# A change to a kernel

A Trainium2 kernel in raw Bass. Each change is traced through the code before it is run; then its result is given, and at the end why.

## The inputs

From the reference program:

~~~python
D_MODEL = 1024
BATCH = 1
SEQ = 256
DEPTH = 2
CHUNK = 64
N_META = 16
N_PAD = CHUNK - N_META
N_MIXERS = 2
RMS_EPS = 1e-6
L2_EPS = 1e-6
GDN_QK_HEADS = 8
GDN_V_HEADS = 16
GDN_HEAD_DIM = 128
GDN_CONV = 4
GDN_KEY_DIM = GDN_QK_HEADS * GDN_HEAD_DIM
GDN_VAL_DIM = GDN_V_HEADS * GDN_HEAD_DIM
GDN_QKV_DIM = 2 * GDN_KEY_DIM + GDN_VAL_DIM
GDN_IN = GDN_QKV_DIM + GDN_VAL_DIM + 2 * GDN_V_HEADS
ML_HEADS = 4
ML_QK_DIM = 128
ML_V_DIM = 256
ML_GATE_CAP = 15.0
ML_QK_TOT = ML_HEADS * ML_QK_DIM
ML_V_TOT = ML_HEADS * ML_V_DIM
ML_IN = 2 * ML_QK_TOT + 2 * ML_V_TOT + 2 * ML_HEADS
FFN_DIM = 2816
FFN_CONV = 3
N_GDN_LAYERS = (DEPTH + 1) // 2
N_ML_LAYERS = DEPTH // 2
CONV_WIDTH = 512
CONV_K = 3
SWA_HEADS = 8
SWA_KV_HEADS = 2
SWA_HEAD_DIM = 64
WINDOW = 128
SWA_BLOCK = 128
GLA_HEADS = 4
GLA_DK = 64
GLA_DV = 128
GLA_GATE_RANK = 16
GLA_GATE_TAU = 16.0
GLA_CHUNK = 64
MLA_HEADS = 4
MLA_Q_RANK = 256
MLA_KV_RANK = 128
MLA_NOPE = 64
MLA_ROPE = 32
MLA_V = 128
MLA_BLOCK = 128
def setup_inputs(seed=0):
    out = dict(first_inputs(seed))
    for name, value in second_inputs(seed + 1).items():
        if name != "x":
            out[name + "_2"] = value
    return out
def setup_inputs(seed=0):
    import zlib
    import numpy as np
    out = dict(_drawn_inputs(seed))
    spreads = {}
    factors = {'ev_sinks_2': 8.0,
     'od_gla_w_gate_2': 3.784,
     'od_gla_b_gate_2': 8.0,
     'od_gla_norm_g_2': 8.0,
     'od_mla_q_norm_g_2': 8.0,
     'od_mla_kv_norm_g_2': 8.0}
    for name, (base, spread) in spreads.items():
        noise = np.random.default_rng([zlib.crc32(name.encode()), seed]).standard_normal(out[name].shape)
        drawn = base * np.exp(spread * noise) if base else spread * noise
        out[name] = __import__('jax').numpy.asarray(drawn.astype(out[name].dtype))
    for name, factor in factors.items():
        out[name] = (out[name] * factor).astype(out[name].dtype)
    return out
~~~

## The kernel

This version passes the check below. Parts that the changes do not touch are left out, as marked.

~~~python
from contextlib import ExitStack
import numpy as np
import concourse.bass as bass
from concourse import mybir
from concourse.alu_op_type import AluOpType as ALU
F32 = mybir.dt.float32
F32R = mybir.dt.float32r
ACT = mybir.ActivationFunctionType
AX = mybir.AxisListType.X
P = 128
D = 1024
KC = D // P
N_META, SEQ = 16, 256
T1 = N_META + SEQ
T2 = SEQ
# ... lines 16 to 18 left out
GK, GV, GD = 8, 16, 128
CHUNKS = ((0, T1 % P), (T1 % P, P), (T1 % P + P, P))
NCH, HEAD_T = len(CHUNKS), T1 % P
LEVELS = [1 << s for s in range(1, HEAD_T.bit_length() - 1)]
NF = NCH - 1
GROWS = 48
# ... lines 25 to 30 left out
FF = 2816
FC = FF // P
# ... lines 33 to 35 left out
SLOTS = 4
AHEAD = 3
BLOCK = 8 * P
class Steps:
# ... lines 40 to 44 left out
    def mark(self, name):
        self.seen += 1
        base, turns = self.loop or (0, 1)
        self.table[name] = (base, self.seen, turns)
        return self.sem, 1
    def repeat(self, turns):
        return _Repeat(self, turns)
    def at(self, name, i=None):
        if not self.counted and name not in self.table:
            return self.sem, 1
        base, seen, turns = self.table[name]
        per_turn = self.table.get(("per turn", base), 0)
        if i is None:
            return self.sem, base + (turns - 1) * per_turn + seen
        return self.sem, i * per_turn + (base + seen)
# ... lines 60 to 64 left out
        self.base = s.seen
# ... lines 66 to 95 left out
          ("ev_in", "tiles", 18), ("ev_out", "wide", 8), ("up2", "tiles", 44), ("down2", "wide", 22),
          ("od_in", "tiles", 17), ("od_out", "wide", 8), ("up3", "tiles", 44), ("down3", "wide", 22)]
FIRST_BLOCK, _n = {}, 0
for _name, _kind, _count in PHASES:
    FIRST_BLOCK[_name] = _n
# ... lines 101 to 103 left out
def constants():
# ... lines 105 to 124 left out
    cols = np.arange(GROWS)[None]
# ... lines 126 to 142 left out
def lay_out(a):
# ... lines 144 to 148 left out
    def ffn(gate, up, down):
# ... lines 150 to 214 left out
    hs = np.concatenate([a["meta_tokens"], a["x"][0]], 0).T.reshape(KC, P, T1).transpose(1, 0, 2)
    return {name: np.ascontiguousarray(v) for name, v in dict(
        stream=stream, params=params, consts=constants(), mla=mla, hs=hs.reshape(P, -1)).items()}
SHAPES = dict(stream=(NBLOCKS, P, BLOCK), params=(P, NPARAM), consts=(P, NCONST), mla=(P, 2304),
              hs=(P, KC * T1))
def build(nc, stream, params, consts, mla, hs_in, out, table):
    ctx = ExitStack()
    def sb(name, shape):
        return ctx.enter_context(nc.sbuf_tensor(name, shape, F32))
    def sem(name):
        return ctx.enter_context(nc.semaphore(name))
    def shared(name, shape, other, other_shape):
        with nc.sbuf_tensor(name, shape, F32) as first:
            pass
        return first, ctx.enter_context(nc.sbuf_tensor(other, other_shape, F32R))
    raw = sb("raw", [P, SLOTS, BLOCK])
    whi = ctx.enter_context(nc.sbuf_tensor("whi", [P, SLOTS, BLOCK], F32R))
    wlo = ctx.enter_context(nc.sbuf_tensor("wlo", [P, SLOTS, BLOCK], F32R))
    par = sb("par", [P, NPARAM])
    con = sb("con", [P, NCONST])
    hs = sb("hs_sb", [P, KC, T1])
    xf, xs = shared("xf", [P, 2 * KC, T1], "xs", [P, 2 * KC, T1])
    y = sb("y", [P, KC, T1])
    sq = sb("sq", [P, KC, T1])
    rs, rsr = shared("rs", [P, 2, T1], "rsr", [P, 2, T1])
# ... lines 240 to 245 left out
    big, hf = shared("big", [P, 48, T1], "hf", [P, 48, T1])
    mix = sb("mix", [P, KC, T1])
    cv = sb("cv", [P, 8, T1])
    work = sb("work", [P, WORK])
    bank = [ctx.enter_context(nc.psum_tensor(f"bank{i}", [P, 512], F32)) for i in range(8)]
    def pv(name, k=0, n=1, rows=P):
        lo = AT[name][0] + k
        return par[0:rows, lo:lo + n]
# ... lines 254 to 256 left out
    ones, ident = cn("ones"), cn("ident")
# ... lines 258 to 260 left out
    block_loaded = [sem(f"block_loaded{s}") for s in range(SLOTS)]
# ... lines 262 to 264 left out
    bank_free = sem("bank_free")
# ... lines 266 to 268 left out
    def S(phase, engine):
        key = f"{phase}_{engine}"
        if key not in steps:
            steps[key] = Steps(sem(key), table, key)
        return steps[key]
    def sp_stream(sp):
        sp.dma_start(hs[:, :, :], hs_in.rearrange("p (c t) -> p c t", t=T1)).then_inc(hs_loaded, 16)
# ... lines 276 to 280 left out
        with sp.Fori(0, rounds - 1) as r:
            for s in range(SLOTS):
                sp.wait_ge(block_split, r * SLOTS + (s + 1))
                sp.dma_start(raw[:, s, :], stream[(r + 1) * SLOTS + s]).then_inc(block_loaded[s], 16)
        for n in range(rounds * SLOTS, NBLOCKS):
            sp.wait_ge(block_split, n - SLOTS + 1)
            sp.dma_start(raw[:, n % SLOTS, :], stream[n]).then_inc(block_loaded[n % SLOTS], 16)
    def split_hi(act, n, i=0):
        s = n % SLOTS
        act.wait_ge(block_loaded[s], i * (16 * 8 // SLOTS) + 16 * (n // SLOTS + 1))
        if n >= SLOTS:
            act.wait_ge(block_used, i * 8 + (n - SLOTS + 1))
        nc.scalar.activation(whi[:, s, :], raw[:, s, :], ACT.Copy).then_inc(hi_split, 1)
    def split_lo(dve, n, i=0):
        s = n % SLOTS
        dve.wait_ge(hi_split, i * 8 + (n + 1))
        nc.vector.tensor_tensor(wlo[:, s, :], raw[:, s, :], whi[:, s, :].bitcast(F32), ALU.subtract).then_inc(block_split, 1)
    def fourth(phase):
        return FIRST_BLOCK[phase] + AHEAD
    def split_all(engine, split, phase, lo=0, count=None):
        b0 = FIRST_BLOCK[phase] + AHEAD + lo
        n = min(count or COUNT[phase] - lo, NBLOCKS - b0)
        if n >= 16:
            with engine.Fori(0, n // 8) as i:
                for j in range(8):
                    split(engine, b0 + j, i)
        for j in range(n // 8 * 8 if n >= 16 else 0, n):
            split(engine, b0 + j)
    def three(out_, slot, c, hi, lo, start, stop):
        w = slice(c * P, (c + 1) * P)
        nc.tensor.matmul(out_, whi[:, slot, w], hi, start=start, stop=False)
        nc.tensor.matmul(out_, whi[:, slot, w], lo, start=False, stop=False)
# ... lines 313 to 319 stand in the diff
                w = slice(k * P, (k + 1) * P)
                pe.wait_ge(*S("norm", "act").at(f"{name}_hi{k}"))
                for j in range(AHEAD):
                    o, s = rhs_out(g0 + j, phase), (b0 + j) % SLOTS
# ... lines 324 to 337 stand in the diff
            g = g0 + j
# ... lines 339 to 345 stand in the diff
            with pe.Fori(0, turns) as i:
                for j in range(AHEAD, AHEAD + 8):
                    tile(j, i)
        for j in range(AHEAD + turns * 8, n):
            tile(j)
    def width(phase):
# ... lines 352 to 359 stand in the diff
        else:
            engine.wait_ge(block_used, used_after(phase))
# ... lines 362 to 368 stand in the diff
            lo = n + k if i is None else i * 8 + (n + k)
            pe.wait_ge(block_split, (0 if i is None else i * 8) + (b0 + k + 1))
            ready(pe, k, i)
            for m in range(8):
# ... lines 373 to 379 stand in the diff
        if n == 22:
            rows(0)
            with pe.Fori(0, 2) as i:
                for k in range(1, 9):
                    rows(k, i)
            for k in range(17, 22):
                rows(k)
        else:
            for k in range(n):
                rows(k)
    def pe_sum(pe, name, g, src, T):
        pe.wait_ge(bank_free, g + 1)
        for m in range(KC):
# ... lines 393 to 401 stand in the diff
        pe_sum(pe, name, g, lambda m: sq[:, m, :], T1)
    def pre_act(act, name, g, ready, meanwhile=lambda: None):
        for m in range(KC):
            ready(act, m)
            nc.scalar.activation(sq[:, m, :], hs[:, m, :], ACT.Square).then_inc(*S("norm", "act").mark(f"{name}_{m}"))
        meanwhile()
        act_scale(act, name, g, rs[:, 0, :], T1, D, eps_1)
        pre_act_hi(act, name)
    def pre_dve(dve, name, row):
        dve.wait_ge(*S("norm", "act").at(f"{name}_scale"))
        for m in range(KC):
            nc.vector.scalar_tensor_tensor(y[:, m, :], hs[:, m, :], pv("norm_w", row * KC + m), rs[:, 0, :],
                                           ALU.mult, ALU.mult).then_inc(*S("norm", "dve").mark(f"{name}_x{m}"))
        for m in range(KC):
            dve.wait_ge(*S("norm", "act").at(f"{name}_hi{m}"))
            nc.vector.tensor_tensor(xs[:, KC + m, :], y[:, m, :], xs[:, m, :].bitcast(F32), ALU.subtract
                                    ).then_inc(*S("norm", "dve").mark(f"{name}_lo{m}"))
    def pre_act_hi(act, name):
        for m in range(KC):
            act.wait_ge(*S("norm", "dve").at(f"{name}_x{m}"))
            nc.scalar.activation(xs[:, m, :], y[:, m, :], ACT.Copy).then_inc(*S("norm", "act").mark(f"{name}_hi{m}"))
    def mix_act(act, name, src, n, ready):
        ready(act)
        for k in range(n):
            nc.scalar.activation(hf[:, k, 0:src(k).shape[1]], src(k), ACT.Copy).then_inc(*S("norm", "act").mark(f"{name}_hi{k}"))
    def mix_dve(dve, name, src, n, ready):
        ready(dve)
        for k in range(n):
            T = src(k).shape[1]
            dve.wait_ge(*S("norm", "act").at(f"{name}_hi{k}"))
            nc.vector.tensor_tensor(hf[:, n + k, 0:T], src(k), hf[:, k, 0:T].bitcast(F32), ALU.subtract
                                    ).then_inc(*S("norm", "dve").mark(f"{name}_lo{k}"))
    FIRST_SUM = 3
    def keep_clock(pe, g, n, lo=0):
# ... lines 436 to 478 stand in the diff
        for m in range(AHEAD + 2, KC):
            scaled(m)
        dve.wait_ge(bank_free, 8 + g)
# ... lines 482 to 526 stand in the diff
            nc.vector.tensor_tensor(xs[:, KC + m, 0:T2], X(m), xs[:, m, 0:T2].bitcast(F32), ALU.subtract
                                    ).then_inc(*S("norm", "dve").mark(f"{name}_lo{m}"))
        for m in range(KC):
            add_y(dve, post, m)
            if m:
                lo(m - 1)
        lo(KC - 1)
        split_lo(dve, fourth("ev_in"))
    def last_act(act, post, name):
        for m in range(KC):
            act.wait_ge(*S("norm", "dve").at(f"{post}_h{m}"))
# ... lines 538 to 556 stand in the diff
                    ins.then_inc(*steps_.mark(f"{tag}_{tap}{a}"))
    CONV0, _c = {}, 0
    for name, n in (("gdn_in", 32), ("up0", 44), ("up1", 44), ("up2", 44), ("up3", 44)):
        CONV0[name] = _c
        _c += n
    def pairs(engine, pair, steps_=None):
        with ExitStack() as loop:
            i = loop.enter_context(engine.Fori(0, 5))
            if steps_:
                loop.enter_context(steps_.repeat(5))
# ... lines 567 to 570 left out
    def ffn_tiles(f, g0, j, i, base):
        t = 2 * j + base
        if f < 2:
            lo = AT[f"ffn{f}"][0]
            W = par[:, lo:lo + 176].rearrange("p (t k) -> p t k", k=4)
            w = [W[:, i * 8 + (t + a) if i is not None else t + a, :] for a in range(2)]
        else:
            w = [None] * 2
        return [(bank[(g0 + t + a) % 8], 2 * j + a, w[a]) for a in range(2)]
    TAIL = 4
    w_bias = head_v[:, 0:8]
    def ffn_act(act, f, g0):
        st, v, b0, c0 = S("ffn", "act"), S("ffn", "dve"), FIRST_BLOCK[f"up{f}"], CONV0[f"up{f}"]
        def pair(j, i, base):
            t, ii = base + 2 * j, 0 if i is None else i
            tiles = ffn_tiles(f, g0, j, i, base)
            split_hi(act, b0 + t + TAIL, ii)
            act.wait_ge(conv_taken, ii * 8 + (c0 + t + 2))
# ... lines 589 to 598 stand in the diff
                    wb = w_bias[:, 2 * j + a:2 * j + a + 1]
                    act.wait_ge(*v.at(f"u{f}_{base}_{j}{a}", i))
                    nc.scalar.activation(wb, tiles[a][0][:, T2:T2 + 1], ACT.Copy).then_inc(*st.mark(f"wb{f}_{base}_{j}{a}"))
                    if a == 0:
                        act.wait_ge(*st.at(f"wb{f}_{base}_{j}0", i))
                        nc.scalar.activation(cv[:, 2 * j, 0:T2], tiles[0][0][:, 0:T2], ACT.Silu, bias=wb).then_inc(*st.mark(f"silu{f}_{base}_{j}"))
                        split_hi(act, b0 + t + 1 + TAIL, ii)
        pairs(act, pair, st)
    def ffn_dve(dve, f, g0):
        st, a_, b0 = S("ffn", "dve"), S("ffn", "act"), FIRST_BLOCK[f"up{f}"]
        T = T1 if f < 2 else T2
        dve.wait_ge(*S("norm", "act").at(f"pre{2 * f + 1}_scale" if f < 2 else f"ln{2 * f - 4}v_scale"))
        def pair(j, i, base):
            t, ii = base + 2 * j, 0 if i is None else i
# ... lines 613 to 625 stand in the diff
                dve.wait_ge(*a_.at(f"wb{f}_{base}_{j}1", i))
                nc.vector.scalar_tensor_tensor(cv[:, 2 * j + 1, 0:T2], tiles[1][0][:, 0:T2], w_bias[:, 2 * j + 1:2 * j + 2], cv[:, 2 * j, 0:T2],
# ... lines 628 to 643 stand in the diff
            nc.gpsimd.tensor_copy(hi, h).then_inc(*st.mark(f"hi{f}_{base}_{j}"))
            pool.wait_ge(*st.at(f"hi{f}_{base}_{j}", i))
            nc.gpsimd.tensor_tensor(lo, h, hi.bitcast(F32), ALU.subtract).then_inc(conv_taken, 2)
        pairs(pool, pair, st)
    def ffn_ready(f):
        def ready(pe, k, i):
            c = 8 + CONV0[f"up{f}"] + 2 * (k + 1)
            pe.wait_ge(conv_taken, c if i is None else i * 16 + c)
        return ready
    G, _g = {}, 0
    for name, n in (("pre0", 1), ("gdn_g", 1), ("gdn_in", 32), ("gdn_out", 8), ("post0", 1), ("pre1", 1), ("up0", 44), ("down0", 8),
                    ("post1", 1), ("pre2", 1), ("ml_in", 13), ("ml_out", 8), ("post2", 1), ("pre3", 1), ("up1", 44),
                    ("down1", 8), ("post3", 1),
                    ("ev_in", 6), ("ev_out", 8), ("lm0", 1), ("lv0", 1), ("up2", 44), ("down2", 8), ("lm1", 1), ("lv1", 1),
                    ("od_in", 17), ("od_out", 8), ("lm2", 1), ("lv2", 1), ("up3", 44), ("down3", 8), ("lm3", 1), ("lv3", 1)):
        G[name] = _g
        _g += n
    def used_after(phase):
        return FIRST_BLOCK[phase] + COUNT[phase]
    at = lambda ap, c: ap[:, CHUNKS[c][0]:CHUNKS[c][0] + CHUNKS[c][1]]
# ... lines 664 to 668 left out
    FULL = slice(HEAD_T, T1)
# ... lines 670 to 689 left out
    c_tmp, st = early[:, 768:800], early[:, 800:804]
# ... lines 691 to 700 left out
    G_tok, bias, el, eG, gt = (tabs[:, NCH * GROWS + n * NCH * GV:NCH * GROWS + (n + 1) * NCH * GV] for n in range(5))
# ... lines 702 to 713 left out
        for n, (lo, m) in enumerate(cols):
# ... lines 715 to 720 left out
    def gdn_gates_act(act):
        g, a_ = G["gdn_g"], S("gdn", "act")
# ... lines 723 to 725 left out
        A(row_x, bank[g % 8][0:GROWS, 0:T1], ACT.Identity, bias=rows("gdn_dt"), scale=rows("gdn_sign")).then_inc(bank_free, 1)
        act.wait_ge(bank_free, 8 + g + 1)
        A(row_t, row_x, ACT.Abs).then_inc(*a_.mark("abs"))
        A(rows("gdn_a_log"), rows("gdn_a_log"), ACT.Exp).then_inc(*a_.mark("ea"))
        act.wait_ge(*a_.at("abs"))
        A(row_t, row_t, ACT.Exp, scale=-1.0).then_inc(*a_.mark("e"))
        act.wait_ge(*a_.at("e"))
        A(row_t, row_t, ACT.Ln, bias=1.0).then_inc(*a_.mark("softplus"))
# ... lines 734 to 736 left out
    def gdn_gates_dve(dve):
        v, a_ = S("gdn", "dve"), S("gdn", "act")
        dve.wait_ge(*a_.at("softplus"))
        nc.vector.scalar_tensor_tensor(row_t, row_x, 0.0, row_t, ALU.max, ALU.add).then_inc(*v.mark("sp"))
        dve.wait_ge(*v.at("sp"))
        nc.vector.tensor_scalar(row_t, row_t, pv("gdn_a_log", rows=GROWS), -1.0, ALU.mult, ALU.mult).then_inc(*v.mark("rows"))
    def gdn_squares_pool(pool):
        pl, c0 = S("gdn", "pool"), CONV0["gdn_in"]
        pool.wait_ge(*S("gates", "pe").at("gdn0"))
        for t in range(2 * GK):
            pool.wait_ge(conv_taken, 8 + c0 + t + 1)
            dst = (y, sq)[t // GK][:, t % GK, :]
            nc.gpsimd.tensor_tensor(dst, big[:, t, :], big[:, t, :], ALU.mult).then_inc(*pl.mark(f"sq{t}"))
    def gdn_in_tiles(j, i):
        lo = AT["gdn_conv"][0]
        W = par[:, lo:lo + 128].rearrange("p (t k) -> p t k", k=4)
        return [(bank[(G["gdn_in"] + 2 * j + a) % 8], 2 * j + a, W[:, i * 8 + (2 * j + a), :]) for a in range(2)]
    def gdn_in_dve(dve):
        st_, g0, b0 = S("gin", "dve"), G["gdn_in"], FIRST_BLOCK["gdn_in"]
        dve.wait_ge(bank_free, 8 + g0)
# ... lines 757 to 761 left out
    def gdn_in_act(act):
        st_, g0, b0, c0 = S("gin", "act"), G["gdn_in"], FIRST_BLOCK["gdn_in"], CONV0["gdn_in"]
        with act.Fori(0, 4) as i, st_.repeat(4):
            for j in range(4):
# ... lines 766 to 771 left out
                act.wait_ge(bank_free, i * 8 + (8 + g0 + 2 * j + 2))
                for a in range(2):
                    nc.scalar.activation(big[:, i * 8 + (2 * j + a), :], cv[:, 2 * j + a, :], ACT.Silu).then_inc(conv_taken, 1)
# ... lines 775 to 788 left out
    def gdn_pe(pe):
        m, v, a_, pl = S("gdn", "pe"), S("gdn", "dve"), S("gdn", "act"), S("gdn", "pool")
        mm, tr = nc.tensor.matmul, nc.tensor.transpose
        first = lambda c: slice(CHUNKS[c][0], CHUNKS[c][0] + P)
# ... lines 793 to 798 left out
        for k in range(GK):
            pe.wait_ge(*pl.at(f"sq{GK + k}"))
# ... lines 801 to 807 left out
        for c, (lo, n) in enumerate(CHUNKS):
# ... lines 809 to 849 left out
        for k in range(GK):
# ... lines 851 to 859 left out
            if k > 1:
                pe.wait_ge(*a_.at(f"D{k - 2}"))
# ... lines 862 to 876 left out
            if k == 1:
                pe.wait_ge(*v.at("st"))
                pe.wait_ge(*a_.at("ckk"))
                mm(bank[2][:, 256:258], cn("later"), st[:, 0:2], start=True, stop=True).then_inc(*m.mark("cH"))
# ... lines 881 to 926 left out
        last.then_inc(*m.mark("cv"))
# ... lines 928 to 1041 left out
        def squares(g, heads):
            for h in heads:
                pe.wait_ge(*a_.at(f"sq{h}"))
# ... lines 1045 to 1081 left out
    def gdn_act(act):
        m, v, a_, pl = S("gdn", "pe"), S("gdn", "dve"), S("gdn", "act"), S("gdn", "pool")
# ... lines 1084 to 1091 left out
        A(rk_row, bank[7][0:GROWS, 0:T1], ACT.Ln, bias=con_eps[0:GROWS, 0:1]).then_inc(*a_.mark("rk_ln"))
        act.wait_ge(*a_.at("rk_ln"))
        A(rk_row, rk_row, ACT.Exp, scale=-0.5).then_inc(*a_.mark("rk"))
# ... lines 1095 to 1100 left out
        A(eg_row, bank[1][0:GROWS, 0:T1], ACT.Exp).then_inc(*a_.mark("eg"))
        A(eG, bank[6][:, 144:192], ACT.Exp).then_inc(*a_.mark("eG"))
        A(gt, bank[6][:, 192:240], ACT.Exp).then_inc(*a_.mark("gt"))
# ... lines 1104 to 1106 left out
        A(el, el, ACT.Exp).then_inc(*a_.mark("el"))
# ... lines 1108 to 1258 left out
        m, v, a_, pl = S("gdn", "pe"), S("gdn", "dve"), S("gdn", "act"), S("gdn", "pool")
# ... lines 1260 to 1424 left out
        nc.vector.tensor_tensor(hf[:, 16 + k, :], big[:, 32 + k, :], hf[:, k, :].bitcast(F32), ALU.subtract).then_inc(*S("norm", "dve").mark(f"gdn_lo{k}"))
# ... lines 1426 to 1429 left out
        m, v, a_, pl = S("gdn", "pe"), S("gdn", "dve"), S("gdn", "act"), S("gdn", "pool")
# ... lines 1431 to 1485 left out
    VB = [(ML_D, ML_E)] + [(ML_A, ML_B)] * (MH - 1)
# ... lines 1487 to 1496 left out
        A(f_row, f_row, ACT.Identity, bias=pv("ml_fb", rows=MH)).then_inc(*s.mark("fb"))
        A(i_row, i_row, ACT.Identity, bias=pv("ml_ib", rows=MH)).then_inc(*s.mark("ib"))
        act.wait_ge(*s.at("fb"))
        A(f_row, f_row, ACT.Tanh, scale=1.0 / GATE_CAP).then_inc(*s.mark("tf"))
        act.wait_ge(*s.at("ib"))
        A(i_row, i_row, ACT.Tanh, scale=1.0 / GATE_CAP).then_inc(*s.mark("i"))
# ... lines 1503 to 1506 left out
        A(s_row, s_row, ACT.Exp, scale=-GATE_CAP).then_inc(*s.mark("ef"))
        act.wait_ge(*s.at("ef"))
        A(s_row, s_row, ACT.Ln, bias=1.0).then_inc(*s.mark("lf"))
        split(2)
    def scan(dve, s, tag, src, other, op, T, meanwhile=lambda n: None):
        step, n = 1, 0
        while step < T:
# ... lines 1514 to 1517 left out
            src, other = other, src
# ... lines 1519 to 1532 left out
        s, a_ = S("ml", "dve"), S("ml", "act")
# ... lines 1534 to 1561 left out
        a_ = S("ml", "act")
# ... lines 1563 to 1566 left out
        b0 = FIRST_BLOCK["ml_in"]
# ... lines 1568 to 1590 left out
        for b, (lo, n) in enumerate(JB):
# ... lines 1592 to 1594 left out
        m, v, a_ = S("ml", "pe"), S("ml", "dve"), S("ml", "act")
# ... lines 1596 to 1601 left out
        for b, (lo, n) in enumerate(JB):
# ... lines 1603 to 1605 left out
        m, v, a_ = S("ml", "pe"), S("ml", "dve"), S("ml", "act")
# ... lines 1607 to 1619 left out
        m, v, a_, pl = S("ml", "pe"), S("ml", "dve"), S("ml", "act"), S("ml", "pool")
# ... lines 1621 to 1632 left out
        m, a_ = S("ml", "pe"), S("ml", "act")
# ... lines 1634 to 1663 left out
    def ml_act(act):
        m, v, a_ = S("ml", "pe"), S("ml", "dve"), S("ml", "act")
# ... lines 1666 to 1675 left out
        def values(h):
            for d in range(2):
                act.wait_ge(*m.at(f"vt{h}{d}"))
                bk = VB[h][d]
# ... lines 1680 to 1691 left out
        def scale(h):
# ... lines 1693 to 1724 left out
        m, v, a_ = S("ml", "pe"), S("ml", "dve"), S("ml", "act")
# ... lines 1726 to 1806 left out
    def ln_src(name):
        def src(m):
# ... lines 1809 to 1816 left out
        name, g, a_ = f"ln{n}", G[f"lm{n}"], S("norm", "act")
# ... lines 1818 to 1830 left out
    def ln_dve(dve, n, which, layer, phase, wide, split):
        name, g = f"ln{n}", G[f"lm{n}"]
        st, a_ = S("norm", "dve"), S("norm", "act")
# ... lines 1834 to 1872 left out
    def residual_dve(dve, n, which, layer):
        st = S("norm", "dve")
# ... lines 1875 to 1884 left out
    def ev_in_act(act):
        g0, b0 = G["ev_in"], FIRST_BLOCK["ev_in"]
# ... lines 1887 to 1891 left out
    def od_in_act(act):
        g0, b0, a_, v = G["od_in"], FIRST_BLOCK["od_in"], S("od", "act"), S("od", "dve")
        for t, (fn, scale) in enumerate(OD_KINDS):
            bk, wb = bank[(g0 + t) % 8], w_bias[:, t % 8:t % 8 + 1]
# ... lines 1896 to 1900 left out
    def od_in_dve(dve):
        g0, b0, v = G["od_in"], FIRST_BLOCK["od_in"], S("od", "dve")
# ... lines 1903 to 1923 left out
        m, v, a_ = S(ph, "pe"), S(ph, "dve"), S(ph, "act")
        mm = nc.tensor.matmul
# ... lines 1926 to 1954 left out
    def attn_act(act, ph, U, sink, slot, meanwhile=lambda n: None):
        m, v, a_ = S(ph, "pe"), S(ph, "dve"), S(ph, "act")
# ... lines 1957 to 1976 left out
    def attn_dve(dve, ph, U, scale, mask, sink, meanwhile=lambda n: None):
        m, v, a_ = S(ph, "pe"), S(ph, "dve"), S(ph, "act")
# ... lines 1979 to 2092 left out
        v, m, a_ = S("swa", "dve"), S("swa", "pe"), S("swa", "act")
        A = nc.scalar.activation
        b0 = FIRST_BLOCK["ev_in"]
# ... lines 2096 to 2145 left out
    def even_dve(dve):
        v, m, a_, e = S("swa", "dve"), S("swa", "pe"), S("swa", "act"), S("ev", "dve")
        ts, stt, tt = nc.vector.tensor_scalar, nc.vector.scalar_tensor_tensor, nc.vector.tensor_tensor
        b0 = FIRST_BLOCK["ev_in"]
# ... lines 2150 to 2161 left out
        def taps(t):
# ... lines 2163 to 2166 left out
            for tap in (1, 2):
                dve.wait_ge(*v.at(f"z{t}_{tap - 1}"))
                stt(o[:, tap:], z[:, 0:T2 - tap], w[tap], o[:, tap:], ALU.mult, ALU.add).then_inc(*v.mark(f"z{t}_{tap}"))
        def masked(j):
# ... lines 2171 to 2178 left out
            for b in range(2):
                stt(pr[:, b * per:(b + 1) * per, :], bank[SCORE_BANKS[j][b]][:, :].rearrange("p (u w) -> p u w", u=per), 64 ** -0.5, mk,
                    ALU.mult, ALU.add).then_inc(*v.mark(f"s{j}_{b}"))
# ... lines 2182 to 2188 left out
        def weights(j):
# ... lines 2190 to 2196 left out
            tt(sm, sm, es, ALU.add).then_inc(*v.mark(f"sd{j}"))
# ... lines 2198 to 2201 left out
        def low(k):
            dve.wait_ge(*S("norm", "act").at(f"ev_hi{k}"))
            tt(hf[:, 8 + k, 0:T2], mix[:, k, 0:T2], hf[:, k, 0:T2].bitcast(F32), ALU.subtract).then_inc(*S("norm", "dve").mark(f"ev_lo{k}"))
# ... lines 2205 to 2244 left out
        mm = nc.tensor.matmul
# ... lines 2246 to 2265 left out
    def gla_keys_act(act, parts):
        A, v, a_ = nc.scalar.activation, S("gla", "dve"), S("gla", "act")
        for part in parts:
            if part == 0:
                act.wait_ge(*v.at("dq"))
                A(QG, QG, ACT.Exp).then_inc(*a_.mark("qg"))
            act.wait_ge(*v.at(f"k{part}"))
            if part < PH:
                A(KG[part], KG[part], ACT.Exp, scale=-1.0).then_inc(*a_.mark(f"k{part}"))
            else:
                A(KP[part - PH], KP[part - PH], ACT.Exp, scale=-1.0).then_inc(*a_.mark(f"k{part}a"))
                A(QP[part - PH], QP[part - PH], ACT.Exp).then_inc(*a_.mark(f"k{part}"))
# ... lines 2278 to 2300 left out
    def odd_pe(pe):
        m, v, a_ = S("gla", "pe"), S("gla", "dve"), S("gla", "act")
        mm = nc.tensor.matmul
# ... lines 2304 to 2307 left out
        pe.wait_ge(*S("mla", "act").at("sq"))
        for t in range(2):
            last = mm(bank[3][:, 0:T2], ones, csq[t], start=(t == 0), stop=(t == 1))
        last = mm(bank[4][:, 0:T2], ones, csq[2], start=True, stop=True)
# ... lines 2312 to 2324 left out
        for h in range(4):
            pe.wait_ge(*a_.at(f"sq{h}"))
            mm(bank[3 + h][:, 0:T2], ones, gs[h], start=True, stop=True).then_inc(*m.mark(f"ss{h}"))
    def odd_act(act):
        m, a_ = S("gla", "pe"), S("gla", "act")
# ... lines 2330 to 2333 left out
        last.then_inc(*S("mla", "act").mark("sq"))
        act.wait_ge(*m.at("gate"))
        for t in range(2):
            A(LA[:, t, :], bank[0][:, t * T2:(t + 1) * T2], ACT.Identity, bias=pv("gla_b", t)).then_inc(*a_.mark(f"x{t}"))
# ... lines 2338 to 2340 left out
        A(LB, LB, ACT.Exp, scale=-1.0).then_inc(*a_.mark("e"))
        act.wait_ge(*a_.at("e"))
        A(LB, LB, ACT.Ln, bias=1.0).then_inc(*a_.mark("ln"))
# ... lines 2344 to 2348 left out
        for h in range(4):
            act.wait_ge(*m.at(f"o{h}"))
            A(gs[h], bank[(0, 1, 2, 7)[h]][:, 0:T2], ACT.Square).then_inc(*a_.mark(f"sq{h}"))
        for h in range(4):
            act.wait_ge(*m.at(f"ss{h}"))
            A(gs[h], bank[3 + h][:, 0:T2], ACT.Ln, scale=1.0 / 128, bias=eps_1).then_inc(*a_.mark(f"l{h}"))
        for h in range(4):
            act.wait_ge(*a_.at(f"l{h}"))
            A(gs[h], gs[h], ACT.Exp, scale=-0.5).then_inc(*a_.mark(f"r{h}"))
    def odd_dve(dve):
        m, v, a_, pl = S("gla", "pe"), S("gla", "dve"), S("gla", "act"), S("gla", "pool")
# ... lines 2360 to 2364 left out
        stt(LA, LB, -1.0 / 16, LA, ALU.mult, ALU.add).then_inc(*v.mark("la"))
# ... lines 2366 to 2386 left out
        for h in range(4):
            dve.wait_ge(*v.at(f"y{h}"))
            stt(mix[:, h, 0:T2], go[h], pv("gla_norm"), big[:, 8 + h, 0:T2], ALU.mult, ALU.mult).then_inc(*v.mark(f"o{h}"))
    def odd_pool(pool):
        a_, pl = S("gla", "act"), S("gla", "pool")
# ... lines 2392 to 2413 left out
        m, v, a_ = S("mla", "pe"), S("mla", "dve"), S("mla", "act")
        mm = nc.tensor.matmul
# ... lines 2416 to 2438 left out
    def mla_norm_act(act):
        m, a_ = S("mla", "pe"), S("mla", "act")
        A = nc.scalar.activation
        act.wait_ge(*m.at("ss"))
        for n, name in enumerate(("q", "kv")):
            A(crs[n], bank[3 + n][:, 0:T2], ACT.Ln, scale=1.0 / (256, 128)[n], bias=eps_1).then_inc(*a_.mark(f"l{name}"))
        for n, name in enumerate(("q", "kv")):
            act.wait_ge(*a_.at(f"l{name}"))
            A(crs[n], crs[n], ACT.Exp, scale=-0.5).then_inc(*a_.mark(f"r{name}"))
    def mla_act(act):
        m, a_ = S("mla", "pe"), S("mla", "act")
# ... lines 2450 to 2457 left out
    def mla_norm_dve(dve):
        v, a_ = S("mla", "dve"), S("mla", "act")
        stt, tt = nc.vector.scalar_tensor_tensor, nc.vector.tensor_tensor
        dve.wait_ge(*a_.at("rkv"))
        for t in range(2):
            stt(cq[t], big[:, 12 + t, 0:T2], pv("mla_qn", t), crs[0], ALU.mult, ALU.mult).then_inc(*v.mark(f"cq{t}"))
        stt(ckv, big[:, 14, 0:T2], pv("mla_kvn"), crs[1], ALU.mult, ALU.mult).then_inc(*v.mark("ckv"))
# ... lines 2465 to 2468 left out
        for h in range(4):
            tt(krot[h][64:96], krr[64:96], tmp96[64:96], ALU.add).then_inc(*v.mark(f"kr{h + 2}"))
    def mla_dve(dve):
# ... lines 2472 to 2474 left out
        for h in range(4):
            bk = bank[(0, 5, 6, 7)[h]]
            dve.wait_ge(*m.at(f"q{h}"))
            tt(qrot[h], bk[0:96, 0:T2], cos, ALU.mult).then_inc(*v.mark(f"qa{h}"))
            dve.wait_ge(*v.at(f"q{h - 1}" if h else "kr5"))
            tt(tmp96, bk[0:96, T2:2 * T2], sin, ALU.mult).then_inc(*v.mark(f"qb{h}"))
            dve.wait_ge(*v.at(f"qb{h}"))
            tt(qrot[h], qrot[h], tmp96, ALU.add).then_inc(*v.mark(f"q{h}"))
# ... lines 2483 to 2490 left out
    eps_1 = con_eps[:, 0:1]
# ... lines 2492 to 2507 left out
    def _(pool):
        nc.gpsimd.memset(con_eps[:, 2:3], LN_EPS).then_inc(*S("init", "pool").mark("epsln"))
        nc.gpsimd.memset(con_eps[:, 0:1], RMS_EPS).then_inc(*S("init", "pool").mark("eps"))
# ... lines 2511 to 2585 left out
    def _(dve):
        nc.vector.memset(rs[:, 0, 0:1], 0.0).then_inc(bank_free, 8)
        nc.vector.memset(rs[:, 1, 0:1], 0.0).then_inc(conv_taken, 8)
# ... lines 2589 to 2609 left out
        split_all(dve, split_lo, "down1", 1, COUNT["down1"] - 2)
        post_dve(dve, "post3", G["post3"], 7, lambda: split_lo(dve, used_after("down1") + AHEAD - 1))
        last_dve(dve, "post3", "b2")
        split_all(dve, split_lo, "ev_in", 1, EV_FIRST)
# ... lines 2614 to 2624 left out
        ln_dve(dve, 2, "ln_mix", 1, 'up3', "od_out", lambda: split_lo(dve, used_after("od_out") + AHEAD - 1))
        ffn_dve(dve, 3, G["up3"])
        residual_dve(dve, 2, "ln_mix", 1)
        split_all(dve, split_lo, "down3", 1)
        ln_dve(dve, 3, "ln_ffn", 1, None, "down3", lambda: split_lo(dve, used_after("down3") + AHEAD - 1))
        residual_dve(dve, 3, "ln_ffn", 1)
    @block.tensor
    def _(pe):
        pe.wait_ge(loaded, 32)
        pre_pe(pe, "pre0", G["pre0"])
# ... lines 2635 to 2641 stand in the diff
        pe_tiles(pe, "up0", G["up0"], "pre1", None, in_wave("pre1"))
        pe_wide(pe, "down0", G["down0"], ffn_ready(0))
        post_pe(pe, "post1", G["post1"])
        pe_tiles(pe, "ml_in", G["ml_in"], "pre2", ML_FIRST, in_wave("pre2"))
        ml_pe(pe)
        pe_wide(pe, "ml_out", G["ml_out"], mix_ready("ml"), ml_banks_read)
        post_pe(pe, "post2", G["post2"])
        pe_tiles(pe, "up1", G["up1"], "pre3", None, in_wave("pre3"))
        pe_wide(pe, "down1", G["down1"], ffn_ready(1))
        post_pe(pe, "post3", G["post3"])
        pe_tiles(pe, "ev_in", G["ev_in"], "b2", EV_FIRST)
# ... lines 2653 to 2682 left out
~~~

## The check

Each version is built for the chip and then run in the instruction-level simulator with its race detector on. The run must end, and the outputs must be finite and agree with the reference within bounds. A version can fail by a data race, a semaphore race, a deadlock, NaN or inf, wrong values, a read of memory that it has not written, or a refusal by the build. The simulator fills memory that was never written with NaN and refuses most reads of bytes that still belong to an earlier tile.

## Change 1, to the kernel above

~~~diff
--- before.py
+++ after.py
@@ -313,7 +313,7 @@
         return nc.tensor.matmul(out_, wlo[:, slot, w], hi, start=False, stop=stop)
     def pe_tiles(pe, phase, g0, name, count=None, meanwhile=lambda k: None):
         b0, n = FIRST_BLOCK[phase], count or COUNT[phase]
-        T = width(phase)
+        T = cols(phase)
         mm = nc.tensor.matmul
         for k in range(KC + 1):
             if k < KC:
@@ -324,14 +324,14 @@
                     if k == 0:
                         pe.wait_ge(block_split, b0 + j + 1)
                         pe.wait_ge(bank_free, g0 + j + 1)
-                    mm(o, whi[:, s, w], xs[:, k, 0:T], start=(k == 0), stop=False)
-                    mm(o, wlo[:, s, w], xs[:, k, 0:T], start=False, stop=False)
+                    mm(o, whi[:, s, w], xs[:, k, T], start=(k == 0), stop=False)
+                    mm(o, wlo[:, s, w], xs[:, k, T], start=False, stop=False)
             if k:
                 meanwhile(k - 1)
                 w = slice((k - 1) * P, k * P)
                 pe.wait_ge(*S("norm", "dve").at(f"{name}_lo{k - 1}"))
                 for j in range(AHEAD):
-                    last = mm(rhs_out(g0 + j, phase), whi[:, (b0 + j) % SLOTS, w], xs[:, KC + k - 1, 0:T], start=False, stop=(k == KC))
+                    last = mm(rhs_out(g0 + j, phase), whi[:, (b0 + j) % SLOTS, w], xs[:, KC + k - 1, T], start=False, stop=(k == KC))
                     if k == KC:
                         last.then_inc(block_used, 1)
         def tile(j, i=0):
@@ -339,7 +339,7 @@
             pe.wait_ge(block_split, i * 8 + (b0 + j + 1))
             pe.wait_ge(bank_free, i * 8 + (g + 1))
             for k in range(KC):
-                last = three(rhs_out(g, phase), (b0 + j) % SLOTS, k, xs[:, k, 0:T], xs[:, KC + k, 0:T], k == 0, k == KC - 1)
+                last = three(rhs_out(g, phase), (b0 + j) % SLOTS, k, xs[:, k, T], xs[:, KC + k, T], k == 0, k == KC - 1)
             last.then_inc(block_used, 1)
         turns = (n - AHEAD) // 8
         if turns:
@@ -352,8 +352,16 @@
         if FIRST_BLOCK[phase] < FIRST_BLOCK["ev_in"]:
             return T1
         return TB if phase in ("up2", "od_in", "up3") else T2
+    CONV_HALO = 2
+    FIRST_TOKEN = {"ml_out": N_META - CONV_HALO, "up1": N_META - CONV_HALO, "down1": N_META}
+    POST_FIRST = {"post0": 0, "post1": 0, "post2": FIRST_TOKEN["ml_out"], "post3": FIRST_TOKEN["down1"]}
+    PRE_FIRST = {"pre1": 0, "pre2": 0, "pre3": FIRST_TOKEN["up1"]}
+    FFN_FIRST = (0, FIRST_TOKEN["up1"], 0, 0)
+    FFN_OUT = (0, FIRST_TOKEN["down1"], 0, 0)
+    def cols(phase):
+        return slice(FIRST_TOKEN.get(phase, 0), width(phase))
     def rhs_out(g, phase):
-        return bank[g % 8][:, 0:width(phase)]
+        return bank[g % 8][:, cols(phase)]
     def wide_done(engine, phase, m):
         if m < 7:
             engine.wait_ge(*S("wide", "pe").at(f"{phase}_m{m}"))
@@ -362,7 +370,7 @@
     ML_HALF = 24
     def pe_wide(pe, phase, g0, ready, bank_ready=lambda pe, b: None):
         b0, n = FIRST_BLOCK[phase], COUNT[phase]
-        T = T1 if b0 < FIRST_BLOCK["ev_in"] else T2
+        T = cols(phase)
         up = ML_HALF if phase == "ml_out" else 0
         def rows(k, i=None):
             at = k if i is None else i * 8 + k
@@ -373,7 +381,7 @@
                 if k == 0 and i is None:
                     pe.wait_ge(bank_free, g0 + m + 1)
                     bank_ready(pe, (g0 + m) % 8)
-                last = three(rhs_out(g0 + m, phase), (b0 + k) % SLOTS, m, hf[:, up + at, 0:T], hf[:, up + lo, 0:T], k == 0, k == n - 1)
+                last = three(rhs_out(g0 + m, phase), (b0 + k) % SLOTS, m, hf[:, up + at, T], hf[:, up + lo, T], k == 0, k == n - 1)
                 if i is None and k == n - 1 and m < 7:
                     last.then_inc(*S("wide", "pe").mark(f"{phase}_m{m}"))
             last.then_inc(block_used, 1)
@@ -393,9 +401,9 @@
             pe.wait_ge(*S("norm", "act").at(f"{name}_{m}"))
             last = nc.tensor.matmul(bank[g % 8][:, 0:T], ones, src(m), start=(m == 0), stop=(m == KC - 1))
         last.then_inc(*S("norm", "pe").mark(name))
-    def act_scale(act, name, g, dst, T, count, eps):
+    def act_scale(act, name, g, dst, T, count, eps, lo=0):
         act.wait_ge(*S("norm", "pe").at(name))
-        nc.scalar.activation(dst, bank[g % 8][:, 0:T], ACT.Ln, bias=eps, scale=1.0 / count).then_inc(bank_free, 1)
+        nc.scalar.activation(dst, bank[g % 8][:, lo:T], ACT.Ln, bias=eps, scale=1.0 / count).then_inc(bank_free, 1)
         act.wait_ge(bank_free, 8 + g + 1)
         nc.scalar.activation(dst, dst, ACT.Exp, scale=-0.5).then_inc(*S("norm", "act").mark(f"{name}_scale"))
     def pre_pe(pe, name, g):
@@ -436,43 +444,45 @@
         pe.wait_ge(bank_free, g + 1)
         for _ in range(n):
             nc.tensor.matmul(bank[g % 8][:, 0:T2], hf[:, lo, 0:P], hf[:, lo + 1, 0:T2], start=True, stop=True)
-    def sums_pe(pe, name, src, g, parts, T):
+    def sums_pe(pe, name, src, g, parts, T, lo=0):
         for m, first, last_one in parts:
             if first:
                 pe.wait_ge(bank_free, g + 1)
             who, mark, ap = src(m)
             pe.wait_ge(*S("norm", who).at(mark))
-            last = nc.tensor.matmul(bank[g % 8][:, 0:T], ones, ap, start=first, stop=last_one)
+            last = nc.tensor.matmul(bank[g % 8][:, lo:T], ones, ap, start=first, stop=last_one)
         if last_one:
             last.then_inc(*S("norm", "pe").mark(name))
     def post_src(name):
+        lo = POST_FIRST[name]
         def src(m):
-            return ("dve", f"{name}_sum{FIRST_SUM - 1}", sq[:, 0, :]) if m == 0 else ("act", f"{name}_{m}", sq[:, m, :])
+            return ("dve", f"{name}_sum{FIRST_SUM - 1}", sq[:, 0, lo:T1]) if m == 0 else ("act", f"{name}_{m}", sq[:, m, lo:T1])
         return src
     def post_pe(pe, name, g):
         sums_pe(pe, name, post_src(name), g, ((3, True, False), (4, False, False), (0, False, False), (5, False, False),
-                                              (6, False, False), (7, False, True)), T1)
+                                              (6, False, False), (7, False, True)), T1, POST_FIRST[name])
         keep_clock(pe, g + 1, 16, ML_HALF if name == "post2" else 0)
     def post_act(act, name, g, phase):
+        lo = POST_FIRST[name]
         for m in range(KC):
             wide_done(act, phase, m)
-            nc.scalar.activation(sq[:, m, :], bank[(g - 8 + m) % 8][:, 0:T1], ACT.Square).then_inc(*S("norm", "act").mark(f"{name}_{m}"))
+            nc.scalar.activation(sq[:, m, lo:T1], bank[(g - 8 + m) % 8][:, lo:T1], ACT.Square).then_inc(*S("norm", "act").mark(f"{name}_{m}"))
         split_hi(act, used_after(phase) + AHEAD - 1)
         act.wait_ge(*S("norm", "pe").at(name))
-        nc.scalar.activation(rs[:, 1, :], bank[g % 8][:, 0:T1], ACT.Ln, bias=eps_1, scale=1.0 / D).then_inc(*S("norm", "act").mark(f"{name}_ln"))
+        nc.scalar.activation(rs[:, 1, lo:T1], bank[g % 8][:, lo:T1], ACT.Ln, bias=eps_1, scale=1.0 / D).then_inc(*S("norm", "act").mark(f"{name}_ln"))
         act.wait_ge(*S("norm", "act").at(f"{name}_ln"))
-        nc.scalar.activation(rs[:, 1, :], rs[:, 1, :], ACT.Exp, scale=-0.5).then_inc(*S("norm", "act").mark(f"{name}_scale"))
+        nc.scalar.activation(rs[:, 1, lo:T1], rs[:, 1, lo:T1], ACT.Exp, scale=-0.5).then_inc(*S("norm", "act").mark(f"{name}_scale"))
     def post_dve(dve, name, g, row, split):
-        v = S("norm", "dve")
+        v, lo = S("norm", "dve"), POST_FIRST[name]
         def scaled(m):
             dve.wait_ge(*S("norm", "act").at(f"{name}_{m}"))
-            nc.vector.tensor_scalar(y[:, m, :], bank[(g - 8 + m) % 8][:, 0:T1], pv("norm_w", row * KC + m), None, ALU.mult).then_inc(bank_free, 1)
+            nc.vector.tensor_scalar(y[:, m, lo:T1], bank[(g - 8 + m) % 8][:, lo:T1], pv("norm_w", row * KC + m), None, ALU.mult).then_inc(bank_free, 1)
         scaled(0)
         for m in range(1, FIRST_SUM):
             dve.wait_ge(*S("norm", "act").at(f"{name}_{m}"))
             if m > 1:
                 dve.wait_ge(*v.at(f"{name}_sum{m - 1}"))
-            nc.vector.tensor_tensor(sq[:, 0, :], sq[:, 0, :], sq[:, m, :], ALU.add).then_inc(*v.mark(f"{name}_sum{m}"))
+            nc.vector.tensor_tensor(sq[:, 0, lo:T1], sq[:, 0, lo:T1], sq[:, m, lo:T1], ALU.add).then_inc(*v.mark(f"{name}_sum{m}"))
         for m in range(1, AHEAD + 2):
             scaled(m)
         split()
@@ -482,45 +492,47 @@
         dve.wait_ge(*S("norm", "act").at(f"{name}_scale"))
         nc.vector.memset(w_bias[:, 0:1], 0.0).then_inc(bank_free, 1)
     def add_y(dve, name, m):
-        v = S("norm", "dve")
-        nc.vector.tensor_tensor(y[:, m, :], y[:, m, :], rs[:, 1, :], ALU.mult).then_inc(*v.mark(f"{name}_y{m}"))
+        v, t = S("norm", "dve"), slice(POST_FIRST[name], T1)
+        nc.vector.tensor_tensor(y[:, m, t], y[:, m, t], rs[:, 1, t], ALU.mult).then_inc(*v.mark(f"{name}_y{m}"))
         dve.wait_ge(*v.at(f"{name}_y{m}"))
-        nc.vector.tensor_tensor(hs[:, m, :], hs[:, m, :], y[:, m, :], ALU.add).then_inc(*v.mark(f"{name}_h{m}"))
-    def pair_sum(dve, name, m, T):
+        nc.vector.tensor_tensor(hs[:, m, t], hs[:, m, t], y[:, m, t], ALU.add).then_inc(*v.mark(f"{name}_h{m}"))
+    def pair_sum(dve, name, m, T, lo=0):
         v = S("norm", "dve")
         dve.wait_ge(*S("norm", "act").at(f"{name}_{m}"))
-        nc.vector.tensor_tensor(sq[:, m, 0:T], sq[:, m - 1, 0:T], sq[:, m, 0:T], ALU.add).then_inc(*v.mark(f"{name}_pair{m}"))
-    def pairs_in_wave(pe, name, g, T):
+        nc.vector.tensor_tensor(sq[:, m, lo:T], sq[:, m - 1, lo:T], sq[:, m, lo:T], ALU.add).then_inc(*v.mark(f"{name}_pair{m}"))
+    def pairs_in_wave(pe, name, g, T, lo=0):
         def src(m):
-            return "dve", f"{name}_pair{m}", sq[:, m, 0:T]
+            return "dve", f"{name}_pair{m}", sq[:, m, lo:T]
         def meanwhile(k):
             if k % 2 == 0 and k:
-                sums_pe(pe, name, src, g, ((k - 1, k == 2, False),), T)
+                sums_pe(pe, name, src, g, ((k - 1, k == 2, False),), T, lo)
             if k == KC - 1:
-                sums_pe(pe, name, src, g, ((KC - 1, False, True),), T)
+                sums_pe(pe, name, src, g, ((KC - 1, False, True),), T, lo)
         return meanwhile
     def next_dve(dve, post, name, row, phase):
+        t = slice(PRE_FIRST[name], T1)
         def lo(m):
             dve.wait_ge(*S("norm", "act").at(f"{name}_hi{m}"))
-            nc.vector.scalar_tensor_tensor(xs[:, KC + m, :], hs[:, m, :], pv("norm_w", row * KC + m), xs[:, m, :].bitcast(F32),
+            nc.vector.scalar_tensor_tensor(xs[:, KC + m, t], hs[:, m, t], pv("norm_w", row * KC + m), xs[:, m, t].bitcast(F32),
                                            ALU.mult, ALU.subtract).then_inc(*S("norm", "dve").mark(f"{name}_lo{m}"))
         for m in range(KC):
             add_y(dve, post, m)
             if m:
                 lo(m - 1)
             if m % 2 == 0 and m:
-                pair_sum(dve, name, m - 1, T1)
+                pair_sum(dve, name, m - 1, T1, t.start)
         lo(KC - 1)
-        pair_sum(dve, name, KC - 1, T1)
+        pair_sum(dve, name, KC - 1, T1, t.start)
         split_lo(dve, fourth(phase))
     def next_act(act, post, name, row, g, phase):
+        t = slice(PRE_FIRST[name], T1)
         for m in range(KC):
             act.wait_ge(*S("norm", "dve").at(f"{post}_h{m}"))
-            nc.scalar.activation(xs[:, m, :], hs[:, m, :], ACT.Copy, scale=pv("norm_w", row * KC + m)).then_inc(*S("norm", "act").mark(f"{name}_hi{m}"))
-            nc.scalar.activation(sq[:, m, :], hs[:, m, :], ACT.Square).then_inc(*S("norm", "act").mark(f"{name}_{m}"))
+            nc.scalar.activation(xs[:, m, t], hs[:, m, t], ACT.Copy, scale=pv("norm_w", row * KC + m)).then_inc(*S("norm", "act").mark(f"{name}_hi{m}"))
+            nc.scalar.activation(sq[:, m, t], hs[:, m, t], ACT.Square).then_inc(*S("norm", "act").mark(f"{name}_{m}"))
             if m == 4:
                 split_hi(act, fourth(phase))
-        act_scale(act, name, g, rs[:, 0, :], T1, D, eps_1)
+        act_scale(act, name, g, rs[:, 0, t], T1, D, eps_1, t.start)
     def last_dve(dve, post, name):
         def lo(m):
             dve.wait_ge(*S("norm", "act").at(f"{name}_hi{m}"))
@@ -538,19 +550,19 @@
             nc.scalar.activation(xs[:, m, 0:T2], X(m), ACT.Copy).then_inc(*S("norm", "act").mark(f"{name}_hi{m}"))
             if m == 4:
                 split_hi(act, fourth("ev_in"))
-    def conv_first(steps_, tag, tiles, taps, a):
+    def conv_first(steps_, tag, tiles, taps, a, lo=0):
         bk, slot, w = tiles[a]
         args = dict(scale=w[:, taps - 1:taps])
         if taps == 3:
             args["bias"] = w[:, taps:taps + 1]
-        nc.scalar.activation(cv[:, slot, :], bk[:, 0:T1], ACT.Identity, **args).then_inc(*steps_.mark(f"{tag}{a}"))
-    def conv_rest(dve, steps_, first, tag, tiles, i, taps):
+        nc.scalar.activation(cv[:, slot, lo:T1], bk[:, lo:T1], ACT.Identity, **args).then_inc(*steps_.mark(f"{tag}{a}"))
+    def conv_rest(dve, steps_, first, tag, tiles, i, taps, lo=0):
         for tap in range(1, taps):
             for a, (bk, slot, w) in enumerate(tiles):
                 o = cv[:, slot, :]
                 dve.wait_ge(*(first.at(f"{tag}{a}", i) if tap == 1 else steps_.at(f"{tag}_{tap - 1}{a}", i)))
-                ins = nc.vector.scalar_tensor_tensor(o[:, tap:T1], bk[:, 0:T1 - tap], w[:, taps - 1 - tap:taps - tap],
-                                                     o[:, tap:T1], ALU.mult, ALU.add)
+                ins = nc.vector.scalar_tensor_tensor(o[:, lo + tap:T1], bk[:, lo:T1 - tap], w[:, taps - 1 - tap:taps - tap],
+                                                     o[:, lo + tap:T1], ALU.mult, ALU.add)
                 if tap == taps - 1 and a == 1:
                     ins.then_inc(bank_free, 2)
                 else:
@@ -589,10 +601,10 @@
             if f < 2:
                 for a in range(2):
                     act.wait_ge(*v.at(f"u{f}_{base}_{j}{a}", i))
-                    conv_first(st, f"f{f}_{base}_{j}", tiles, 3, a)
+                    conv_first(st, f"f{f}_{base}_{j}", tiles, 3, a, FFN_FIRST[f])
                 split_hi(act, b0 + t + 1 + TAIL, ii)
                 act.wait_ge(bank_free, ii * 8 + (8 + g0 + t + 2))
-                o = cv[:, 2 * j, :]
+                o = cv[:, 2 * j, FFN_OUT[f]:T1]
                 nc.scalar.activation(o, o, ACT.Silu).then_inc(*st.mark(f"silu{f}_{base}_{j}"))
             else:
                 for a in range(2):
@@ -613,13 +625,13 @@
             tiles = ffn_tiles(f, g0, j, i, base)
             def scaled(a):
                 dve.wait_ge(block_used, ii * 8 + (b0 + t + a + 1))
-                u = tiles[a][0][:, 0:T]
-                nc.vector.tensor_tensor(u, u, rs[:, 0, 0:T], ALU.mult).then_inc(*st.mark(f"u{f}_{base}_{j}{a}"))
+                u = tiles[a][0][:, FFN_FIRST[f]:T]
+                nc.vector.tensor_tensor(u, u, rs[:, 0, FFN_FIRST[f]:T], ALU.mult).then_inc(*st.mark(f"u{f}_{base}_{j}{a}"))
             scaled(0)
             split_lo(dve, b0 + t + TAIL, ii)
             scaled(1)
             if f < 2:
-                conv_rest(dve, st, a_, f"f{f}_{base}_{j}", tiles, i, 3)
+                conv_rest(dve, st, a_, f"f{f}_{base}_{j}", tiles, i, 3, FFN_FIRST[f])
                 split_lo(dve, b0 + t + 1 + TAIL, ii)
             else:
                 split_lo(dve, b0 + t + 1 + TAIL, ii)
@@ -628,16 +640,16 @@
                                                ALU.add, ALU.mult).then_inc(bank_free, 2)
         pairs(dve, pair, st)
     def ffn_pool(pool, f, g0):
-        st, T = S("ffn", "pool"), T1 if f < 2 else T2
+        st, t = S("ffn", "pool"), slice(FFN_OUT[f], T1 if f < 2 else T2)
         def pair(j, i, base):
             ii = 0 if i is None else i
             k = base // 2 + j
-            h = cv[:, 2 * j + 1, 0:T]
-            hi = hf[:, k if i is None else i * 4 + k, 0:T]
-            lo = hf[:, FC + k if i is None else i * 4 + (FC + k), 0:T]
+            h = cv[:, 2 * j + 1, t]
+            hi = hf[:, k if i is None else i * 4 + k, t]
+            lo = hf[:, FC + k if i is None else i * 4 + (FC + k), t]
             if f < 2:
                 pool.wait_ge(*S("ffn", "act").at(f"silu{f}_{base}_{j}", i))
-                nc.gpsimd.tensor_tensor(h, cv[:, 2 * j, 0:T], h, ALU.mult).then_inc(*st.mark(f"h{f}_{base}_{j}"))
+                nc.gpsimd.tensor_tensor(h, cv[:, 2 * j, t], h, ALU.mult).then_inc(*st.mark(f"h{f}_{base}_{j}"))
                 pool.wait_ge(*st.at(f"h{f}_{base}_{j}", i))
             else:
                 pool.wait_ge(bank_free, ii * 8 + (8 + g0 + base + 2 * j + 2))
@@ -2635,7 +2647,7 @@
         gates_pe(pe, "gdn", G["gdn_g"], ((0, GROWS),), "gdn_gates", GROWS, T1, xk, lambda k: S("norm", "dve").at(f"pre0_x{k}"))
         pe_tiles(pe, "gdn_in", G["gdn_in"], "pre0", 32)
         gdn_pe(pe)
-        in_wave = lambda name: pairs_in_wave(pe, name, G[name], T1)
+        in_wave = lambda name: pairs_in_wave(pe, name, G[name], T1, PRE_FIRST[name])
         ln_wave = lambda n: pairs_in_wave(pe, f"ln{n}v", G[f"lv{n}"], T2)
         pe_wide(pe, "gdn_out", G["gdn_out"], mix_ready("gdn"), gdn_banks_read)
         post_pe(pe, "post0", G["post0"])
~~~

### Trace

1. Hunks in order.
- `pe_tiles`: `T` becomes the slice `cols(phase)`. Touches `xs` reads and bank outputs.
- After `width`: adds `CONV_HALO`, `FIRST_TOKEN`, `POST_FIRST`, `PRE_FIRST`, `FFN_FIRST`, `FFN_OUT` and `cols`; `rhs_out` starts at the first token.
- `pe_wide`: `hf` reads are sliced the same way.
- `act_scale`, `sums_pe`, `post_src`, `post_pe`, `post_act`, `post_dve`, `add_y`: first column `lo` on `sq`, `rs`, `y`, `hs` and banks.
- `pair_sum`, `pairs_in_wave`, `next_dve`, `next_act`: first column on `sq`, `xs`, `rs`.
- `conv_first`, `conv_rest`, `ffn_act`, `ffn_dve`, `ffn_pool`: first columns on `cv`, banks and `hf`.
- `in_wave` passes `PRE_FIRST[name]`. No semaphore increment or wait is added or removed.

2. Numbers. `N_META - CONV_HALO` = 14 and T1 = 272. Columns are 14:272 (258) for `ml_out` and `up1`, and 16:272 (256) for `down1`. Every other phase starts at 0. The other wide phases before `ev_in` keep 0:272. `ev_out`, `down2`, `od_out` and `down3` get 0:T2 from `width`, the value of the old `T`. `up2`, `od_in` and `up3` keep 0:TB. Output and moving operand share one slice, so their shapes match.

3. Are the new operands legal? An fp32 start at column 14 is byte 56, and at 16 is byte 64, both multiples of 4 as the Trainium skill's SBUF page requires. Output ends at byte 1088, inside the 2048-byte bank. Partitions still start at 0. Counts 258 and 256 stay below 512. The Trainium skill states no further start rule for float32r.

4. Names. `pe_tiles` uses `cols` before its definition in the text, but the body runs only when the blocks are traced, after `build` has defined it. `for n, (lo, m) in enumerate(cols)` sits in a helper called with `((0, GROWS),)`; its header is left out, though that argument fits a local parameter. `ffn_pool` defines `t` outside `pair`, and its `pair` never assigns `t`. `next_dve` keeps `lo` as a function and uses `t.start` for the number. `post_dve` has a number `lo`, used by `scaled`. The visible post names are post0 to post3, and the `in_wave` names are pre1 to pre3; both tables cover them.

5. `ml_out` into post2. `three(rhs_out(g0 + m, phase), ... hf[:, up + at, T] ...)` opens each bank with `k == 0` over 14:272. `post_act` reads `[:, lo:T1]` with lo = 14 and writes `sq[:, m, 14:272]`. `scaled` reads the same bank columns into `y`. For m = 1 and 2, `sq[:, 0, lo:T1]` accumulates. `post_src` sends m = 0, 3, 4, 5, 6, 7 to the sum. Part 3 has start=True and 7 has stop=True, both on columns 14:272. `Ln` and `Exp` write `rs[:, 1, 14:272]`, and `add_y` reads exactly that. `hs` is updated from 14. No column outside the written range is read.

6. pre3. `next_act` writes `xs[:, m, 14:]` and `sq[:, m, 14:]` after `post2_h{m}`. `pair_sum` for m = 1, 3, 5, 7 adds on 14:272. `meanwhile` issues sum 1 at k = 2 with start, 3 at k = 4, 5 at k = 6, and 7 at k = 7 with stop, all with lo = 14. `act_scale` reads `bank[g % 8][:, 14:272]` into a 258-column `rs[:, 0, t]`. `pre_act` keeps its full-width default. `up1` reads `xs[:, k, T]` and `xs[:, KC + k, T]` from 14, which are the written columns.

7. `up1` convolution. `scaled` multiplies bank columns 14:272 by `rs[:, 0, 14:272]`. `conv_first` writes `cv` 14:272. Tap 1 writes 15:272 from bank 14:271; tap 2 writes 16:272 from bank 14:270. Both operand pairs are equal in length: 257 and 256. Column 16 thus receives tokens 16, 15 and 14, the complete causal window. Columns 14 and 15 are incomplete. Does anyone use them? `o = cv[:, 2 * j, FFN_OUT[f]:T1]` and the pool's `t` both start at 16, so they are dropped.

8. Slot reuse of `cv` columns 14 and 15 between loop trips. Tap 1 wrote column 15. Tap 2 waits on tap 1's mark, and the second tile's last tap increments `bank_free` by 2. ScalarE waits `bank_free` at `8 + g0 + t + 2` before its Silu. The next writer of the slot is ScalarE, after that wait, so the dropped columns are ordered too, without depending on the pool reading them. First trip, middle trip and the tail use the same counts as before.

9. `down1`. The pool writes `hf` rows k and FC + k over 16:272. `pe_wide` reads hi row 0 with lo row 22 first, a loop trip such as i = 1, k = 4 as rows 12 and 34, and last rows 21 and 43, all 16:272. `conv_taken` still rises by 2 per pair. Post3 reads and writes 16:272 in the banks, `sq`, `rs`, `y` and `hs`.

10. Is anything still reading the skipped columns? `keep_clock` does: `hf[:, lo, 0:P], hf[:, lo + 1, 0:T2]`. For post2 lo = 24, and `pe_wide` shows this is the `ML_HALF` part; its conversion helper writes each row's full source width. For post3 lo = 0, so rows 0 and 1, columns 0:16, now hold data from before `up1`. Were they ever written? `ffn_pool` for f = 0 wrote rows 0 and 1 over 0:272, so they are not empty. The mLSTM phase may have rewritten them through `big`; those lines are left out. Such a write precedes `ml_out` in the kernel, and PE has since waited on `post2`, `pre3` and `up1` chains from ScalarE, VectorE and the pool.

11. What could the stale values do? `keep_clock` writes bank (g + 1) % 8 with start=True and stop=True, and nobody consumes it. The next group, `ev_in`, starts with `start=(k == 0)`, which overwrites its columns on a `first_mm` write, as the Trainium skill's PSUM page says. The values reach no output. A non-finite leftover in `big` cannot be excluded from the printed lines, but ordinary activations were held there.

12. Values after post3. `last_dve` and `last_act` convert `X(m)` into 256 columns; its definition is left out, but T2 = SEQ = 256 with 16 meta tokens dropped matches `hs` 16:272. The last column of tokens needed is complete: convolution needs 14 and 15 from `hs`, which post2 updated. Recurrence and attention over the meta tokens finish before `ml_out`, so they lose nothing. Later layers write `rs`, `y` and `sq` over their own ranges.

13. Weighing. Each trimmed consumer has a producer covering it, and every semaphore count stands. The riskiest access is `keep_clock` in post3 on columns 0:16 of `hf` rows 0 and 1. It closes on the f = 0 pool writes and on the discarded bank. The remaining doubt is the unseen mLSTM writes and `X(m)`. The version is expected to pass.

Verdict before the run: it passes the check (chance of passing: 85 in 100).

### Result

The version read memory that it had not written, or went out of bounds.

~~~text
RuntimeError: Attempt to read data for sbuf tensor hf (id: 25) accessed memory that's potentially conflicting with
  - big (line 227, 
~~~

## Trying a fix

Step 10 names the access: `keep_clock` for post3 reads `hf` rows 0 and 1 from column 0. The cut message's read of `hf` against `big` is likely this one, in columns 0:16. The clock matmuls must start at `POST_FIRST[name]`, since filler needs only current columns.

~~~diff
--- before.py
+++ after.py
@@ -441,8 +441,8 @@
                                     ).then_inc(*S("norm", "dve").mark(f"{name}_lo{k}"))
     FIRST_SUM = 3
-    def keep_clock(pe, g, n, lo=0):
+    def keep_clock(pe, g, n, lo=0, first=0):
         pe.wait_ge(bank_free, g + 1)
         for _ in range(n):
-            nc.tensor.matmul(bank[g % 8][:, 0:T2], hf[:, lo, 0:P], hf[:, lo + 1, 0:T2], start=True, stop=True)
+            nc.tensor.matmul(bank[g % 8][:, 0:T2], hf[:, lo, first:first + P], hf[:, lo + 1, first:first + T2], start=True, stop=True)
     def sums_pe(pe, name, src, g, parts, T, lo=0):
         for m, first, last_one in parts:
@@ -462,5 +462,5 @@
         sums_pe(pe, name, post_src(name), g, ((3, True, False), (4, False, False), (0, False, False), (5, False, False),
                                               (6, False, False), (7, False, True)), T1, POST_FIRST[name])
-        keep_clock(pe, g + 1, 16, ML_HALF if name == "post2" else 0)
+        keep_clock(pe, g + 1, 16, ML_HALF if name == "post2" else 0, POST_FIRST[name])
     def post_act(act, name, g, phase):
         lo = POST_FIRST[name]
~~~

Post3 now reads 16:144 and 16:272, which the pool wrote for `down1`; post2 reads 14:142 and 14:270 of the mLSTM half, which `ml_out` also reads. Shapes, the output range and every count stay, and the default keeps other callers as they were. The remaining risk is a left-out reader of the skipped columns, perhaps another `keep_clock` call before `hf` is refilled, or a later fault that this one hid. Chance of passing: 84 in 100.

The patched version passed the check.

The run confirms that moving the `keep_clock` reads removes the refusal; the patched version was not run on a chip. It cures the fault for post3, adds no wait and gives up no part of the change. "must start at `POST_FIRST[name]`" is too strong for post2: `ml_out` read its rows from column 0 before the change, so that call needed no shift. No run tested post2's shift alone. That other callers exist is a guess at left-out lines.

## Why change 1 failed

`big, hf = shared("big", [P, 48, T1], "hf", [P, 48, T1])` lays both names on the same bytes, row for row. Before the change, `up1` wrote columns 0:272 of the rows that post3's `keep_clock` reads, so the last write to every byte read was made under `hf`. Change 1 left columns 0:16 with an older owner; that this was a mLSTM write through `big` is likely, as those lines are left out. That the refused read is one in `keep_clock` follows from the run, since the patch alters no other read.

The rule comes from the check's text: most reads of bytes that still belong to an earlier tile are refused.

On a chip the stale bytes enter only bank (g + 1) % 8, whose result nobody reads. `ev_in` opens that bank with `start=(k == 0)`, and by the Trainium skill's PSUM page a first matmul overwrites what it writes. Only the checker objects; the chip case is not run.

The trace in hindsight. Step 10 quoted the right lines and saw that columns 0:16 were no longer written. It then asked whether the bytes had ever been written and whether the writes were ordered. The test that counts is under which name they were last written. It even noted that mLSTM may have rewritten them through `big`, and step 13 still closed the access on the f = 0 pool writes.

The printed code pointed the other way: `shared` gives `big` and `hf` one address, and `ML_HALF if name == "post2" else 0` keeps post2's dummy matmuls away from the lower rows, a sign that those rows then hold something other than `hf` data.

Step 11's argument that the bank is discarded bears on the chip, not on the read check. Its remark that "ordinary activations were held there" had no line behind it. For the post2 rows, step 10 relied on a conversion helper whose call for `ml_out` is not printed. Its conclusion holds for another reason: in the kernel before change 1, `pe_wide` reads `hf[:, up + at, 0:T]` with T = T1 on those rows and passes, so they were written under `hf` over 0:272, and change 1 narrows no write to them before `post2`: in `ffn_pool` only f = 1 is narrowed, and it runs later.

To carry over. When a change narrows the columns a phase writes into a buffer aliased under two names, list every reader of that buffer, dummy clock-keeping matmuls included, and check that each column read was last written under the reader's own name. A discarded result does not excuse the read in the checker.
